# Latent attention phase: alternating halves of the turned-probability buffers in the short sequence, and a new order of transposes, weighing, preparation and output-weight splits on three engines

A Trainium2 kernel in raw Bass, reviewed for correctness before it was run.

## The reference

~~~python
import math
import jax, jax.numpy as jnp
from jax import lax
import numpy as np
D_MODEL = 1024
BATCH = 1
SEQ = 512
DEPTH = 1
DEC_BATCH = 1
DEC_SEQ = 1024
PAST_LEN = 128
H_RET = 8
DK_RET = 64
DV_RET = 64
RET_CHUNK = 128
H_MLA = 4
MLA_Q_RANK = 256
MLA_KV_RANK = 128
MLA_NOPE = 128
MLA_ROPE = 64
MLA_V = 128
Q_BLOCK = 128
ROPE_BASE = 10000.0
D_MIX = H_RET * DV_RET + H_MLA * MLA_V
D_IN = 2 * H_RET * DK_RET + 2 * H_RET * DV_RET + MLA_Q_RANK + MLA_KV_RANK + MLA_ROPE
N_GROUPS = 4
EXPERTS_PER_GROUP = 8
N_EXPERTS = N_GROUPS * EXPERTS_PER_GROUP
TOP_K = 2
D_EXPERT = 512
MOE_BLOCK = 128
EPS = 1e-6
kernel_name = 'hymba_retnet_mla_hmoe_encoder'
def _rmsnorm(x, g):
    xf = x.astype(jnp.float32)
    y = xf * lax.rsqrt(jnp.mean(xf * xf, axis=-1, keepdims=True) + EPS)
    return (y * g.astype(jnp.float32)).astype(x.dtype)
def _rope_tables(seq, dim):
    inv = 1.0 / (ROPE_BASE ** (jnp.arange(0, dim, 2, dtype=jnp.float32) / dim))
    ang = jnp.arange(seq, dtype=jnp.float32)[:, None] * inv[None, :]
    return jnp.cos(ang), jnp.sin(ang)
def _apply_rope(x, cos, sin):
    half = x.shape[-1] // 2
    xf = x.astype(jnp.float32)
    x1, x2 = xf[..., :half], xf[..., half:]
    c = cos[None, :, None, :]
    s = sin[None, :, None, :]
    return jnp.concatenate([x1 * c - x2 * s, x2 * c + x1 * s], axis=-1).astype(x.dtype)
def _excl_scan(s_chunks, decay_c, reverse):
    def step(carry, s_n):
        return carry * decay_c[None, :, None, None] + s_n, carry
    _, out = lax.scan(step, jnp.zeros_like(s_chunks[0]), s_chunks, reverse=reverse)
    return out
def _retention_bidir(q, k, v, log_decay):
    B, S, H, dk = q.shape
    dv = v.shape[-1]
    C = RET_CHUNK
    N = S // C
    lg = -jnp.exp(log_decay.astype(jnp.float32))
    lf, lb = lg[0], lg[1]
    idx = jnp.arange(C, dtype=jnp.float32)
    diff = idx[:, None] - idx[None, :]
    d_f = jnp.where(diff >= 0, jnp.exp(lf[:, None, None] * jnp.maximum(diff, 0.0)), 0.0)
    d_b = jnp.where(diff < 0, jnp.exp(lb[:, None, None] * jnp.maximum(-diff, 0.0)), 0.0)
    dmat = d_f + d_b
    qc = q.reshape(B, N, C, H, dk)
    kc = k.reshape(B, N, C, H, dk)
    vc = v.reshape(B, N, C, H, dv)
    scores = jnp.einsum('bnihd,bnjhd->bnhij', qc, kc, preferred_element_type=jnp.float32) * dmat[None, None]
    intra = jnp.einsum('bnhij,bnjhe->bnihe', scores, vc.astype(jnp.float32))
    w_kf = jnp.exp(lf[None, :] * (C - 1 - idx)[:, None])
    w_kb = jnp.exp(lb[None, :] * idx[:, None])
    s_f = jnp.einsum('bnjhd,bnjhe->nbhde', kc * w_kf[None, None, :, :, None], vc.astype(jnp.float32))
    s_b = jnp.einsum('bnjhd,bnjhe->nbhde', kc * w_kb[None, None, :, :, None], vc.astype(jnp.float32))
    st_f = _excl_scan(s_f, jnp.exp(lf * C), reverse=False)
    st_b = _excl_scan(s_b, jnp.exp(lb * C), reverse=True)
    q_f = qc * jnp.exp(lf[None, :] * (idx + 1.0)[:, None])[None, None, :, :, None]
    q_b = qc * jnp.exp(lb[None, :] * (C - idx)[:, None])[None, None, :, :, None]
    inter = jnp.einsum('bnihd,nbhde->bnihe', q_f, st_f) + jnp.einsum('bnihd,nbhde->bnihe', q_b, st_b)
    return (intra + inter).reshape(B, S, H, dv)
def _mla_attention(qn, qr, kn, kr, v):
    B, S, H, dn = qn.shape
    dr = qr.shape[-1]
    dv = v.shape[-1]
    nq = S // Q_BLOCK
    scale = (dn + dr) ** -0.5
    qn_b = qn.reshape(B, nq, Q_BLOCK, H, dn).swapaxes(0, 1)
    qr_b = qr.reshape(B, nq, Q_BLOCK, H, dr).swapaxes(0, 1)
    def attend(args):
        qnb, qrb = args
        s = (jnp.einsum('bqhd,bkhd->bhqk', qnb, kn, preferred_element_type=jnp.float32)
             + jnp.einsum('bqhr,bkr->bhqk', qrb, kr, preferred_element_type=jnp.float32)) * scale
        p = jax.nn.softmax(s, axis=-1)
        return jnp.einsum('bhqk,bkhd->bqhd', p.astype(v.dtype), v)
    o = lax.map(attend, (qn_b, qr_b))
    return o.swapaxes(0, 1).reshape(B, S, H * dv)
def _hier_moe(h, w_rg, w_re, w_g, w_u, w_d):
    B, S, D = h.shape
    T = B * S
    xt = h.reshape(T, D)
    pg = jax.nn.softmax(jnp.einsum('td,dg->tg', xt, w_rg, preferred_element_type=jnp.float32), axis=-1)
    g_sel = jnp.argmax(pg, axis=-1)
    p_sel = jnp.take_along_axis(pg, g_sel[:, None], axis=1)
    le = jnp.einsum('td,de->te', xt, w_re, preferred_element_type=jnp.float32).reshape(T, N_GROUPS, EXPERTS_PER_GROUP)
    le_sel = jnp.take_along_axis(le, g_sel[:, None, None], axis=1)[:, 0]
    pe = jax.nn.softmax(le_sel, axis=-1)
    top_p, top_i = lax.top_k(pe, TOP_K)
    top_p = top_p / jnp.sum(top_p, axis=-1, keepdims=True)
    gate = p_sel * top_p
    eid = g_sel[:, None] * EXPERTS_PER_GROUP + top_i
    A = T * TOP_K
    flat_e = eid.reshape(A)
    flat_tok = jnp.repeat(jnp.arange(T, dtype=jnp.int32), TOP_K)
    flat_w = gate.reshape(A)
    order = jnp.argsort(flat_e)
    se = flat_e[order]
    counts = jnp.bincount(flat_e, length=N_EXPERTS)
    starts = jnp.cumsum(counts) - counts
    pcounts = (counts + MOE_BLOCK - 1) // MOE_BLOCK * MOE_BLOCK
    pends = jnp.cumsum(pcounts)
    pstarts = pends - pcounts
    dest = pstarts[se] + (jnp.arange(A, dtype=jnp.int32) - starts[se])
    P = (A + MOE_BLOCK - 1) // MOE_BLOCK * MOE_BLOCK + N_EXPERTS * MOE_BLOCK
    nb = P // MOE_BLOCK
    tok_sorted = flat_tok[order]
    x_pad = jnp.zeros((P, D), h.dtype).at[dest].set(xt[tok_sorted])
    blk_e = jnp.minimum(jnp.searchsorted(pends, jnp.arange(nb, dtype=pends.dtype) * MOE_BLOCK, side='right'), N_EXPERTS - 1)
    def expert_block(args):
        xb, e = args
        return (jax.nn.silu(xb @ w_g[e]) * (xb @ w_u[e])) @ w_d[e]
    y_pad = lax.map(expert_block, (x_pad.reshape(nb, MOE_BLOCK, D), blk_e)).reshape(P, D)
    contrib = (y_pad[dest] * flat_w[order][:, None]).astype(h.dtype)
    y = jnp.zeros((T, D), h.dtype).at[tok_sorted].add(contrib)
    return y.reshape(B, S, D)
def _layer(x, g_mix, w_in, ret_log_decay, ret_gn_g, mla_q_norm_g, w_q_up, mla_kv_norm_g, w_kv_up,
           w_out, g_ffn, w_router_group, w_router_expert, w_exp_gate, w_exp_up, w_exp_down):
    B, S, _ = x.shape
    h = _rmsnorm(x, g_mix)
    proj = jnp.einsum('bsd,de->bse', h, w_in)
    sizes = [H_RET * DK_RET, H_RET * DK_RET, H_RET * DV_RET, H_RET * DV_RET, MLA_Q_RANK, MLA_KV_RANK, MLA_ROPE]
    cuts = []
    acc = 0
    for sz in sizes[:-1]:
        acc += sz
        cuts.append(acc)
    rq, rk, rv, rg, cq, ckv, kr = jnp.split(proj, cuts, axis=-1)
    cos_r, sin_r = _rope_tables(S, DK_RET)
    q = _apply_rope(rq.reshape(B, S, H_RET, DK_RET), cos_r, sin_r)
    k = _apply_rope(rk.reshape(B, S, H_RET, DK_RET), cos_r, sin_r) * (DK_RET ** -0.5)
    v = rv.reshape(B, S, H_RET, DV_RET)
    ret = _retention_bidir(q, k, v, ret_log_decay)
    mu = jnp.mean(ret, axis=-1, keepdims=True)
    var = jnp.mean(jnp.square(ret - mu), axis=-1, keepdims=True)
    ret = ((ret - mu) * lax.rsqrt(var + EPS)).reshape(B, S, H_RET * DV_RET) * ret_gn_g.astype(jnp.float32)
    ret_out = (jax.nn.silu(rg.astype(jnp.float32)) * ret).astype(x.dtype)
    cos_m, sin_m = _rope_tables(S, MLA_ROPE)
    qh = jnp.einsum('bsr,re->bse', _rmsnorm(cq, mla_q_norm_g), w_q_up).reshape(B, S, H_MLA, MLA_NOPE + MLA_ROPE)
    qn = qh[..., :MLA_NOPE]
    qr = _apply_rope(qh[..., MLA_NOPE:], cos_m, sin_m)
    kvh = jnp.einsum('bsr,re->bse', _rmsnorm(ckv, mla_kv_norm_g), w_kv_up).reshape(B, S, H_MLA, MLA_NOPE + MLA_V)
    kn = kvh[..., :MLA_NOPE]
    vm = kvh[..., MLA_NOPE:]
    krr = _apply_rope(kr.reshape(B, S, 1, MLA_ROPE), cos_m, sin_m)[:, :, 0]
    mla_out = _mla_attention(qn, qr, kn, krr, vm)
    mix = jnp.concatenate([ret_out, mla_out], axis=-1)
    x = x + jnp.einsum('bse,ed->bsd', mix, w_out)
    x = x + _hier_moe(_rmsnorm(x, g_ffn), w_router_group, w_router_expert, w_exp_gate, w_exp_up, w_exp_down)
    return x
def setup_inputs(seed: int = 0) -> dict:
    key = jax.random.key(seed)
    ks = jax.random.split(key, 20)
    f32 = jnp.float32
    nrm = lambda k, shape, scale: jax.random.normal(k, shape, f32) * scale
    base_decay = -(5.0 + jnp.arange(H_RET, dtype=f32)) * math.log(2.0)
    return {
        'x_prompt': nrm(ks[0], (BATCH, SEQ, D_MODEL), 1.0),
        'x_sample': nrm(ks[1], (DEC_BATCH, DEC_SEQ, D_MODEL), 1.0),
        'g_mix': 1.0 + nrm(ks[2], (DEPTH, D_MODEL), 0.01),
        'w_in': nrm(ks[3], (DEPTH, D_MODEL, D_IN), D_MODEL ** -0.5),
        'ret_log_decay': base_decay[None, None, :] + nrm(ks[4], (DEPTH, 2, H_RET), 0.1),
        'ret_gn_g': 1.0 + nrm(ks[5], (DEPTH, H_RET * DV_RET), 0.01),
        'mla_q_norm_g': 1.0 + nrm(ks[6], (DEPTH, MLA_Q_RANK), 0.01),
        'w_q_up': nrm(ks[7], (DEPTH, MLA_Q_RANK, H_MLA * (MLA_NOPE + MLA_ROPE)), MLA_Q_RANK ** -0.5),
        'mla_kv_norm_g': 1.0 + nrm(ks[8], (DEPTH, MLA_KV_RANK), 0.01),
        'w_kv_up': nrm(ks[9], (DEPTH, MLA_KV_RANK, H_MLA * (MLA_NOPE + MLA_V)), MLA_KV_RANK ** -0.5),
        'w_out': nrm(ks[10], (DEPTH, D_MIX, D_MODEL), D_MIX ** -0.5),
        'g_ffn': 1.0 + nrm(ks[11], (DEPTH, D_MODEL), 0.01),
        'w_router_group': nrm(ks[12], (DEPTH, D_MODEL, N_GROUPS), D_MODEL ** -0.5),
        'w_router_expert': nrm(ks[13], (DEPTH, D_MODEL, N_EXPERTS), D_MODEL ** -0.5),
        'w_exp_gate': nrm(ks[14], (DEPTH, N_EXPERTS, D_MODEL, D_EXPERT), D_MODEL ** -0.5),
        'w_exp_up': nrm(ks[15], (DEPTH, N_EXPERTS, D_MODEL, D_EXPERT), D_MODEL ** -0.5),
        'w_exp_down': nrm(ks[16], (DEPTH, N_EXPERTS, D_EXPERT, D_MODEL), D_EXPERT ** -0.5),
        'g_final': 1.0 + nrm(ks[17], (D_MODEL,), 0.01),
    }
def reference(x_prompt, x_sample, g_mix, w_in, ret_log_decay, ret_gn_g, mla_q_norm_g, w_q_up,
              mla_kv_norm_g, w_kv_up, w_out, g_ffn, w_router_group, w_router_expert,
              w_exp_gate, w_exp_up, w_exp_down, g_final):
    def trunk(x):
        for l in range(DEPTH):
            x = _layer(x, g_mix[l], w_in[l], ret_log_decay[l], ret_gn_g[l], mla_q_norm_g[l], w_q_up[l],
                       mla_kv_norm_g[l], w_kv_up[l], w_out[l], g_ffn[l], w_router_group[l],
                       w_router_expert[l], w_exp_gate[l], w_exp_up[l], w_exp_down[l])
        return _rmsnorm(x, g_final)
    y_prompt = trunk(x_prompt)
    y_sample = trunk(x_sample)
    return (y_prompt, y_sample)
_drawn_inputs = setup_inputs
def setup_inputs(seed=0):
    import zlib
    import numpy as np
    out = dict(_drawn_inputs(seed))
    spreads = {}
    factors = {'g_mix': 3.03,
     'ret_gn_g': 5.763,
     'mla_q_norm_g': 8.0,
     'mla_kv_norm_g': 7.256,
     'g_ffn': 3.097,
     'g_final': 5.744}
    for name, (base, spread) in spreads.items():
        noise = np.random.default_rng([zlib.crc32(name.encode()), seed]).standard_normal(out[name].shape)
        drawn = base * np.exp(spread * noise) if base else spread * noise
        out[name] = __import__('jax').numpy.asarray(drawn.astype(out[name].dtype))
    for name, factor in factors.items():
        out[name] = (out[name] * factor).astype(out[name].dtype)
    return out
~~~

## The kernel before

This version passed the check below.

Parts that the change does not touch are left out, as marked.

~~~python
from contextlib import ExitStack
import numpy as np
import concourse.bass as bass
from concourse import mybir
F32 = mybir.dt.float32
F32R = mybir.dt.float32r
BF16 = mybir.dt.bfloat16
I32 = mybir.dt.int32
U32 = mybir.dt.uint32
ALU = mybir.AluOpType
ACT = mybir.ActivationFunctionType
AX = mybir.AxisListType
P = 128
D = 1024
KD = D // P
SEQS = ((0, 4), (4, 8))
TILES = 12
TOK = TILES * P
HR, DR = 8, 64
RW = HR * DR
HM, NOPE, ROPE, VD = 4, 128, 64, 128
QRANK, KVRANK = 256, 128
CW = QRANK + KVRANK + ROPE
D_IN = 4 * RW + CW
EPS = 1e-6
M_KT, M_V, M_CT = 0, 512, 1024
M_W = 1536
W_QN, W_KT, W_VT, W_QR, W_CAT = 0, 1024, 1536, 2048, 2560
class Steps:
# ... lines 30 to 40 left out
    def chain(self, ins):
        self.done(ins)
        self.settle()
def pairs(eng, tiles, body):
    for half in (0, 1):
        body(0, half, False)
# ... lines 47 to 64 left out
def phase_sem(nc, sems, name):
    sems.append(nc.alloc_semaphore(name))
    return sems[-1]
SPACE_WORDS = 36504
class Space:
    KEYS, WORK, Q_HI, Q_LO, VALUES = 0, 8192, 12288, 17920, 14336
    ST, PARTS, TABS, KV, TURNED_HI, TURNED_LO = 14336, 18944, 19968, 23040, 25088, 29184
    ROPE, IDENT, ABSORB, SMALL = 33280, 34816, 34944, 36480
# ... lines 73 to 82 left out
def phase_project(nc, block, sems, space, lat, x_all, x_turned_all, w_in, g_mix, g_q, g_kv, rope, ident_d, log_decay, gn_g, dist_d, index_d, span_d,
                  mid, mixT, w_cat):
    shared, absorb, ident = space.shared, space.absorb, space.ident
    with ExitStack() as ctx:
# ... lines 87 to 89 left out
        N = TILES
        NST = 6
        HW = DR // 2
# ... lines 93 to 138 left out
        V, K, Q, C, G = range(5)
        COLS = {Q: (0, RW), K: (RW, RW), V: (2 * RW, RW), G: (3 * RW, RW), C: (4 * RW, CW)}
        SLOT = {K: 2, V: 1, Q: 0, G: 2, C: 1}
# ... lines 142 to 175 left out
        TAIL = sum(1 for step in scan_steps if step[0] == N - 1)
# ... lines 177 to 181 left out
        def _(sp):
# ... lines 183 to 200 left out
            def load_kv(t):
# ... lines 202 to 204 left out
                else:
                    sp.wait_ge(s_o, t - 1)
                sp.dma_start(kv[:, t % 2, :], mid[t][:, 0:1024]).then_inc(s_kv[t % 2], 16)
            load_x(0)
# ... lines 209 to 226 left out
            for t in range(N):
                if t == 4:
                    sp.wait_ge(s_o, 3)
                    sp.dma_start(absorb, w_cat[:, 0:W_VT]).then_inc(lat.s_absorb, 16)
                if t + 2 < N:
# ... lines 232 to 244 left out
        def _(pool):
# ... lines 246 to 249 left out
            pool.dma_start(spans, span_d).then_inc(s_tabs, 16)
            pool.dma_start(index[:], index_d).then_inc(s_tabs, 16)
            pool.dma_start(rate[:].rearrange("p a h -> p (a h)"),
                           log_decay.rearrange("a h -> (a h)").partition_broadcast(P)).then_inc(s_tabs, 16)
# ... lines 254 to 292 left out
        def take_last(act):
            act.wait_ge(s_rt, N)
            act.wait_ge(s_rst, 16 * (N - 1))
            nc.scalar.copy(retT, pO[:]).then_inc(s_rtev, 1)
        def bank_of_turned(pe):
            pe.wait_ge(s_rtev, N - 1)
# ... lines 299 to 301 left out
        def _(pe):
# ... lines 303 to 341 left out
            def outputs(t):
# ... lines 343 to 350 left out
                for h in range(HR):
# ... lines 352 to 356 left out
                    for a in range(2):
                        ins = pe.matmul(out[a], qs[:, h, half[a]], st[t][:, h, :], start=False, stop=True)
                ins.then_inc(s_o, 1)
            def turn(t):
                pe.wait_ge(s_ret, t + 1)
# ... lines 362 to 437 left out
        def _(act):
            def hi_of_x(n):
# ... lines 440 to 442 left out
                elif n > N + 1:
                    act.wait_ge(s_pg, n - 1 - N)
                nc.scalar.copy(xT_hi[:, n % 2, :], x_turned).then_inc(s_hi, 1)
            def split_w(m):
                k, _, hi, _, raw = piece(m)
# ... lines 448 to 473 left out
            def take_keys(t):
                act.wait_ge(s_kt, t + 1)
                if t >= 2:
                    act.wait_ge(s_kvst[t % 2], 16 * (t // 2))
                nc.scalar.copy(kv[:, t % 2, 0:512], pT[:]).then_inc(s_ktev, 1)
            def take_own(t):
                act.wait_ge(s_own, t + 1)
# ... lines 481 to 501 left out
            def latent_norm(t):
# ... lines 503 to 511 left out
                nc.scalar.activation(croot[:, 1:2], cssq[:, 1:2], ACT.Sqrt, bias=eps[:, 0:1],
                                     scale=1.0 / KVRANK).then_inc(s_croot, 1)
            def take_turned(t):
                act.wait_ge(s_rt, t + 1)
                if t:
                    act.wait_ge(s_rst, 16 * t)
                else:
                    act.wait_ge(s_wlo, 5 * KD)
                nc.scalar.copy(retT, pT[:]).then_inc(s_rtev, 1)
            def take_queries(t, r):
                act.wait_ge(s_qt, 2 * t + r + 1)
                if t:
                    act.wait_ge(s_ps, t)
                    act.wait_ge(s_qs, 2 * t)
                nc.scalar.copy(qd[:, 4 * r:4 * r + 4, :].rearrange("p h i -> p (h i)"), pT[:]).then_inc(s_qd, 1)
            def square_out(t):
                act.wait_ge(s_o, t + 1)
                if t:
                    act.wait_ge(s_rt, t)
# ... lines 531 to 543 left out
            def take_latent(t):
                act.wait_ge(s_ct, t + 1)
                if t:
                    act.wait_ge(s_cst, 16 * t)
                nc.scalar.copy(ct[:], pT[:]).then_inc(s_ctev, 1)
            act.wait_ge(s_const, 32)
            act.wait_ge(s_eps, 1)
# ... lines 551 to 604 left out
        def _(dve):
# ... lines 606 to 705 left out
            def decayed(t, odd):
                dve.wait_ge(s_ps, t + 1)
                dve.wait_ge(s_wk, 2)
                if t:
                    dve.wait_ge(s_o, t)
                else:
                    dve.wait_ge(s_wlo, 5 * KD)
                nc.vector.tensor_tensor(sc[:, odd].rearrange("p a i -> p (a i)"), pP[odd][:],
                                        dmat[:, odd].rearrange("p a i -> p (a i)"), ALU.mult).then_inc(s_sc, 1)
            def weigh_queries(t, r):
                dve.wait_ge(s_qd, 2 * t + r + 1)
                if t:
                    dve.wait_ge(s_o, t)
                else:
                    dve.wait_ge(s_own, N)
# ... lines 721 to 775 left out
            for first, tiles in SEQS:
                nc.vector.memset(st[first][0:DR], 0.0)
                nc.vector.memset(st[first + tiles - 1][DR:P], 0.0).then_inc(s_zero, 1)
            dve.wait_ge(s_zero, 2)
            dve.wait_ge(s_tabs, 160)
# ... lines 781 to 827 left out
OUT_HI = ((15, 18), (16, 19), (11, 3), (0, 1), (2, 4), (14, 17), (26, 27), (10, 30))
OUT_LO = ((21, 24), (22, 25), (13, 8), (5, 6), (7, 9), (20, 23), (29, 28), (12, 31))
# ... lines 830 to 832 left out
SCALE = float(NOPE + ROPE) ** -0.5
class Latent:
# ... lines 835 to 854 left out
    def upper_absorb(self, act):
        act.wait_ge(self.s_absorb, 16)
        self.nc.scalar.copy(self.w_hi[:, 0:W_VT], self.absorb).then_inc(self.s_whi, 1)
    def upper_rest(self, act):
        act.wait_ge(self.s_w, 16)
# ... lines 860 to 874 left out
    def upper_tile(self, act, t):
# ... lines 876 to 878 left out
        self.nc.scalar.copy(self.cq_hi[:, :, cols], x3[:, 0:2, :])
        self.nc.scalar.copy(self.key_hi[:, :, cols], x3[:, 2:4, :]).then_inc(self.s_chi, 1)
    def lower_tile(self, pool, t):
        pool.wait_ge(self.s_chi, t + 1)
# ... lines 883 to 890 left out
def phase_latent(nc, block, sems, space, lat, w_out, mixT, turn_last, take_last, bank_of_turned, bank_of_outputs):
    with ExitStack() as ctx:
# ... lines 893 to 904 left out
        qr = [shared[:, 13312:16384].rearrange("p (h s) -> p h s", h=2),
              rounded("c_qr", Space.TABS, 2 * TOK).rearrange("p (h s) -> p h s", h=2)]
        pT3_hi, pT3_lo = (rounded(name, first, 4096).rearrange("p (k s) -> p k s", k=8)
                          for name, first in (("c_pT_hi", Space.TURNED_HI), ("c_pT_lo", Space.TURNED_LO)))
        rot_flat = words("c_rot", Space.KV, 2048)
        rot = rot_flat.rearrange("p (a t h d) -> p a t h d", a=2, t=2, h=HM)
        oT = [words("c_oT0", Space.KEYS + 4 * TOK + 1536, 512), words("c_oT1", Space.VALUES + 2 * TOK, 512)]
        nmax, total, share = (words(name, Space.SMALL + 8 * i, 2) for i, name in enumerate(("c_nmax", "c_total", "c_share")))
        part1, part2 = (absorb[:, i * 512:(i + 1) * 512].rearrange("p (t h d) -> p t h d", t=2, h=HM) for i in range(2))
        o_raw = [absorb[:, 0:1024], rot_flat[:, 0:1024]]
        p_sb = [work[:, i * 1024:(i + 1) * 1024] for i in range(2)]
# ... lines 916 to 927 left out
        s_f, s_fhi, s_flo = sem("f"), sem("fhi"), sem("flo")
        s_s, s_peak, s_exp, s_share, s_pn = sem("s"), sem("peak"), sem("exp"), sem("share"), sem("pn")
        s_pt, s_phi, s_plo = sem("pt"), sem("phi"), sem("plo")
        s_o, s_oev, s_ost = sem("o"), sem("oev"), [sem("ost0"), sem("ost1")]
        groups = [(0, h, 0) for h in range(HM)] + [(1, h, b) for h in range(HM) for b in (1, 2)]
        NG_ = len(groups)
        units = [(s, h, b, j) for s, h, b in groups for j in range(4)]
        NU = len(units)
        halves = [SEQS[s][1] // 4 for s, _, _, _ in units]
        done = [sum(halves[:u]) for u in range(NU + 1)]
        def banks(u):
            return [0, 1] if halves[u] == 2 else [u % 2]
        def bank_free(u, i):
            for v in range(u - 1, -1, -1):
                if banks(u)[i] in banks(v):
                    return done[v] + banks(v).index(banks(u)[i]) + 1
            return 0
        weighed = [sum(2 if s else 1 for s, _, _ in groups[:g]) for g in range(NG_ + 1)]
        def q_bank(g):
            return ps[g // 2][:, (g % 2) * 512:(g % 2 + 1) * 512] if g < HM else side[g - HM] if g < HM + 2 else pz[:]
        def v_bank(i):
            return side[0] if i == 1 else pz
        def r_bank(n):
            return (po[:], pz[:], side[0], side[1], side[0], side[1])[n]
        def turned(n, half):
            if n < 2:
                return pt[:, half * 512:(half + 1) * 512]
            return pz[:] if half == 0 else side[n % 2]
        @block.sync
        def _(sp):
            def load_out(i):
                if i < 2:
                    sp.wait_ge(s_rot, 6)
                    sp.wait_ge(s_a, 12)
                else:
                    sp.wait_ge(s_olo, i - 1)
                first = RW + i * P if i < HM else (i - HM) * P
                sp.dma_start(o_raw[i % 2], w_out[first:first + P, :]).then_inc(s_oraw[i % 2], 16)
            def keep_out(g):
# ... lines 967 to 1000 left out
        def _(pe):
# ... lines 1002 to 1079 left out
            def scores(u):
                s, h, b, j = units[u]
                g = u // 4
                first, tiles = SEQS[s]
                if u >= 2:
                    pe.wait_ge(s_exp, u - 1)
                pe.wait_ge(s_qlo, g + 2 if u == 17 else g + 1)
                pe.wait_ge(s_aev, 4 if s == 0 else 12)
                pe.wait_ge(s_clo, first + tiles)
                pe.wait_ge(s_zero, 1)
                q, qcols = slice(j * P, (j + 1) * P), slice(b * 512 + j * P, b * 512 + (j + 1) * P)
                for c in range(tiles // 4):
                    out = ps[u % 2][:, c * 512:(c + 1) * 512]
                    k = slice(first * P + c * 512, first * P + (c + 1) * 512)
                    three_passes(pe, out, q_hi[:, g % 4, q], q_lo[:, g % 4, q], key_hi[:, 0, k], key_lo[:, 0, k],
                                 True, False)
                    pe.matmul(out, qr[h // 2][:, h % 2, qcols], key_hi[:, 1, k], start=False, stop=False)
                    ins = pe.matmul(out, qr[h // 2][:, h % 2, qcols], key_lo[:, 1, k], start=False, stop=True)
                ins.then_inc(s_s, 1)
            def transposes(u, part):
                pe.wait_ge(s_pn, u + 1)
                for i, c in list(enumerate(banks(u)))[part]:
                    if bank_free(u, i):
                        pe.wait_ge(s_plo, bank_free(u, i))
                    else:
                        pe.wait_ge(s_aev, 4)
                    for k in range(4):
                        ins = pe.transpose(pt[:, c * 512 + k * P:c * 512 + (k + 1) * P],
                                           pn_sb[u % 2][:, (4 * i + k) * P:(4 * i + k + 1) * P], ident[:])
                    ins.then_inc(s_pt, 1)
            def weigh(g, part):
                s, h, b = groups[g]
                first, tiles = SEQS[s]
                pe.wait_ge(s_plo, done[4 * g + 4])
                if g:
                    pe.wait_ge(s_oev, g)
                else:
                    pe.wait_ge(s_turn, 1)
                pe.wait_ge(s_vlo, 1 if s == 0 else 3)
                for k in range(4 * part, 4 * part + 4):
                    ins = three_passes(pe, po[:], v_hi[:, first + k, :], v_lo[:, first + k, :],
                                       pT3_hi[:, k, :], pT3_lo[:, k, :], k == 0, k == tiles - 1)
                ins.then_inc(s_o, 1)
            def weigh_last(pair):
                first, tiles = SEQS[groups[NG_ - 1][0]]
                pe.wait_ge(s_plo, done[NU - 2 + 2 * pair])
                pe.wait_ge(s_oev, NG_ - 1)
                cols = slice(256 * pair, 256 * (pair + 1))
                for k in range(tiles):
                    ins = three_passes(pe, po[:, cols], v_hi[:, first + k, :], v_lo[:, first + k, :],
                                       pT3_hi[:, k, cols], pT3_lo[:, k, cols], k == 0, k == tiles - 1)
                ins.then_inc(s_o, 1)
            def prepare(u):
                if u in (0, 1):
                    rotary(u + 2)
                elif u in (3, 5, 7, 9):
                    turn((u + 1) // 2)
                elif u in (4, 6):
                    rotary(u // 2 + 2)
                elif u in (10, 11):
# ... lines 1140 to 1151 left out
            pe.wait_ge(s_wlo, 1)
            for h in range(HM):
                for k in range(2):
                    c0, n0 = (2 * h + k) * P, W_QN + h * 256 + k * P
# ... lines 1156 to 1161 left out
            bank_of_turned(pe)
            values(0)
            values(1)
            queries(0)
            rotary(1)
            queries(1)
            turn_last(pe)
            queries(2)
            queries(3)
            turn(0)
            turn(1)
            scores(0)
            scores(1)
            for u in range(NU):
                if u + 2 < NU:
                    scores(u + 2)
                if u % 4 == 0:
                    aside(u)
                if u >= 4 and u % 4 == 0:
                    weigh(u // 4 - 1, 0)
                transposes(u, slice(0, 1))
                if u > 4 * HM and u % 4 == 0:
                    aside(u + 1)
                    weigh(u // 4 - 1, 1)
                transposes(u, slice(1, 2))
                prepare(u)
                if u == NU - 2:
                    weigh_last(0)
            weigh_last(1)
        @block.scalar
        def _(act):
            def take_m(c):
                act.wait_ge(s_m, c + 1)
                nc.scalar.activation(m_hi[:, c * 512:(c + 1) * 512], pt[:, c * 512:(c + 1) * 512], ACT.Copy,
                                     scale=SCALE).then_inc(s_mhi, 1)
            def take_values(b):
                act.wait_ge(s_v, 2 * b + 1)
                nc.scalar.copy(v_hi[:, 4 * b:4 * b + 4, :].rearrange("p t d -> p (t d)"),
                               v_bank(2 * b)[:]).then_inc(s_vhi, 1)
            def take_queries(g):
                act.wait_ge(s_q, g + 1)
                if g >= 4:
                    act.wait_ge(s_s, 4 * (g - 3))
                nc.scalar.copy(q_hi[:, g % 4, :], q_bank(g)).then_inc(s_qhi, 1)
            def rot_hi(n):
                act.wait_ge(s_rot, n + 1)
                x = rot[:, n % 2, :, :, DR:2 * DR].rearrange("p t h d -> p (t h) d")
                nc.scalar.copy(rot[:, n % 2, :, :, 0:DR].rearrange("p t h d -> p (t h) d").bitcast(F32R),
                               x).then_inc(s_rhi, 1)
            def take_turned(n):
                for half in range(2):
                    act.wait_ge(s_a, 2 * n + half + 1)
                    nc.scalar.copy(qr[half][:, :, 2 * n * P:2 * (n + 1) * P],
                                   turned(n, half).rearrange("p (h i) -> p h i", h=2)).then_inc(s_aev, 1)
            def split_out(h):
                act.wait_ge(s_oraw[h % 2], 16 * (h // 2 + 1))
                if h:
                    act.wait_ge(s_f, 2 * h)
                else:
                    act.wait_ge(s_m, 2)
                nc.scalar.copy(w_hi[:, 0:1024], o_raw[h % 2]).then_inc(s_ohi, 1)
            def split_mix(k):
                act.wait_ge(s_oraw[k % 2], 16 * (k // 2 + 3))
                act.wait_ge(s_q, 11 if k == 0 else 12)
                if k >= 2:
                    act.wait_ge(s_f, 8)
                for c in range(2):
                    ins = nc.scalar.copy(out_piece(shared, OUT_HI, k, c), o_raw[k % 2][:, c * 512:(c + 1) * 512])
                ins.then_inc(s_ohi, 1)
            def take_fold(h, c):
                act.wait_ge(s_f, 2 * h + c + 1)
                act.wait_ge(s_rot, 6)
                act.wait_ge(s_s, (0, 0, 24, 32)[h])
                nc.scalar.copy(out_piece(shared, OUT_HI, HM + h, c), pz[:]).then_inc(s_fhi, 1)
            def expo(u):
                S = SEQS[units[u][0]][1] * P
                act.wait_ge(s_peak, u + 1)
                if u >= 2:
                    act.wait_ge(s_pn, u - 1)
                else:
                    act.wait_ge(s_wlo, 2)
                one = slice(u % 2, u % 2 + 1)
                nc.scalar.activation(p_sb[u % 2][:, 0:S], ps[u % 2][:, 0:S], ACT.Exp, bias=nmax[:, one],
                                     accum_out=total[:, one]).then_inc(s_exp, 1)
            def take_hi(u, part):
                g, j = u // 4, u % 4
                for i, c in list(enumerate(banks(u)))[part]:
                    act.wait_ge(s_pt, done[u] + i + 1)
                    if g:
                        act.wait_ge(s_o, weighed[g] - (1 if g > HM and i == 0 else 0))
                    nc.scalar.copy(pT3_hi[:, 4 * i:4 * i + 4, j * P:(j + 1) * P],
                                   pt[:, c * 512:(c + 1) * 512].rearrange("p (k i) -> p k i", k=4)
                                   ).then_inc(s_phi, 1)
            def take_out(g):
                act.wait_ge(s_o, weighed[g + 1])
                if g >= 2:
                    act.wait_ge(s_ost[g % 2], 16 * (g // 2))
                nc.scalar.copy(oT[g % 2], po[:]).then_inc(s_oev, 1)
            def prepare(u):
                if u == 0:
                    split_tile(8)
                elif u == 1:
                    split_tile(9)
                    rot_hi(2)
                elif u == 3:
                    rot_hi(3)
                    take_turned(2)
                elif u == 4:
                    split_tile(10)
                elif u == 5:
                    split_tile(11)
                    rot_hi(4)
                    take_turned(3)
                elif u == 7:
                    rot_hi(5)
                    take_turned(4)
                elif u == 9:
                    take_turned(5)
                elif u in (10, 11):
                    take_queries(u - 6)
                elif u in (12, 14):
                    take_values(u // 2 - 5)
                if u in (14, 22, 30, 38):
                    split_out(u // 8 - 1)
                elif u in (39, 42):
                    split_mix((39, 42).index(u))
            def aside(u):
                if u % 4 == 0 and 20 <= u <= 40:
                    take_queries(u // 4 + 1)
                elif u % 4 == 1 and 21 <= u <= 41:
                    take_fold((u - 17) // 8, (u - 17) // 4 % 2)
                elif u == 16:
                    take_fold(0, 0)
                elif u == 44:
                    take_fold(3, 1)
            def split_tile(t):
                lat.upper_tile(act, t)
            take_m(0)
            take_m(1)
            split_tile(2)
            split_tile(3)
            take_values(0)
            take_queries(0)
            rot_hi(0)
            take_queries(1)
            take_last(act)
            take_queries(2)
            take_queries(3)
            rot_hi(1)
            split_tile(4)
            split_tile(5)
            take_turned(0)
            take_turned(1)
            split_tile(6)
            split_tile(7)
            expo(0)
            for u in range(NU):
                if u + 1 < NU:
                    expo(u + 1)
                if u % 4 == 0:
                    aside(u)
                take_hi(u, slice(0, 1))
                if u > 4 * HM and u % 4 == 0:
                    aside(u + 1)
                if u >= 4 and u % 4 == 0:
                    take_out(u // 4 - 1)
                take_hi(u, slice(1, 2))
                prepare(u)
            split_mix(2)
            split_mix(3)
            take_out(NG_ - 1)
        @block.vector
        def _(dve):
            def take_m(c):
                cols = slice(c * 512, (c + 1) * 512)
                dve.wait_ge(s_mhi, c + 1)
                nc.vector.scalar_tensor_tensor(out=m_lo[:, cols], in0=pt[:, cols], scalar=SCALE,
                                               in1=m_hi[:, cols].bitcast(F32), op0=ALU.mult,
                                               op1=ALU.subtract).then_inc(s_mlo, 1)
            def take_values(b):
                dve.wait_ge(s_v, 2 * b + 2)
                nc.vector.tensor_copy(v_lo[:, 4 * b:4 * b + 4, :].rearrange("p t d -> p (t d)"),
                                      v_bank(2 * b + 1)[:]).then_inc(s_vlo, 1)
            def take_queries(g):
                dve.wait_ge(s_qhi, g + 1)
                nc.vector.tensor_tensor(q_lo[:, g % 4, :], q_bank(g), q_hi[:, g % 4, :].bitcast(F32),
                                        ALU.subtract).then_inc(s_qlo, 1)
            def rotate(n):
# ... lines 1350 to 1354 left out
                if n:
                    dve.wait_ge(s_rot, n)
                x4 = r_bank(n).rearrange("p (t h d) -> p t h d", t=2, h=HM)
                hw = DR // 2
                turn = angles[:, 2 * n:2 * n + 2]
                cos, sin = (turn[:, :, a, :].unsqueeze(2).broadcast_to([P, 2, HM, DR]) for a in range(2))
                nc.vector.tensor_tensor(part1, x4, cos, ALU.mult)
                nc.vector.tensor_tensor(part2[:, :, :, 0:hw], x4[:, :, :, hw:DR], sin[:, :, :, 0:hw], ALU.mult)
# ... lines 1363 to 1366 left out
            def rot_lo(n):
                dve.wait_ge(s_rhi, n + 1)
                hi, lo = (rot[:, n % 2, :, :, a * DR:(a + 1) * DR] for a in range(2))
                nc.vector.tensor_tensor(lo, lo, hi, ALU.subtract).then_inc(s_rlo, 1)
            def split_out(h):
                dve.wait_ge(s_ohi, h + 1)
                nc.vector.tensor_tensor(w_lo[:, 0:1024], o_raw[h % 2], w_hi[:, 0:1024].bitcast(F32),
                                        ALU.subtract).then_inc(s_olo, 1)
            def split_mix(k):
                dve.wait_ge(s_ohi, HM + k + 1)
                for c in range(2):
                    ins = nc.vector.tensor_tensor(out_piece(shared, OUT_LO, k, c), o_raw[k % 2][:, c * 512:(c + 1) * 512],
                                                  out_piece(shared, OUT_HI, k, c).bitcast(F32), ALU.subtract)
                ins.then_inc(s_olo, 1)
            def take_fold(h, c):
                dve.wait_ge(s_fhi, 2 * h + c + 1)
                nc.vector.tensor_tensor(out_piece(shared, OUT_LO, HM + h, c), pz[:],
                                        out_piece(shared, OUT_HI, HM + h, c).bitcast(F32), ALU.subtract).then_inc(s_flo, 1)
            def peak(u):
                S = SEQS[units[u][0]][1] * P
                dve.wait_ge(s_s, u + 1)
                nc.vector.tensor_reduce(nmax[:, u % 2:u % 2 + 1], ps[u % 2][:, 0:S], AX.X, ALU.max,
                                        negate=True).then_inc(s_peak, 1)
            def normalize(u):
                S = SEQS[units[u][0]][1] * P
                one = slice(u % 2, u % 2 + 1)
                dve.wait_ge(s_exp, u + 1)
                nc.vector.reciprocal(share[:, one], total[:, one]).then_inc(s_share, 1)
                dve.wait_ge(s_share, u + 1)
                if u >= 2:
                    dve.wait_ge(s_pt, done[u - 1])
                nc.vector.tensor_scalar(pn_sb[u % 2][:, 0:S], p_sb[u % 2][:, 0:S], share[:, one], None,
                                        ALU.mult).then_inc(s_pn, 1)
            def take_lo(u):
                j = u % 4
                if u == 4 * HM:
                    dve.wait_ge(lat.s_rst, 16 * TILES)
                for i, c in enumerate(banks(u)):
                    dve.wait_ge(s_phi, done[u] + i + 1)
                    nc.vector.tensor_tensor(pT3_lo[:, 4 * i:4 * i + 4, j * P:(j + 1) * P],
                                            pt[:, c * 512:(c + 1) * 512].rearrange("p (k i) -> p k i", k=4),
                                            pT3_hi[:, 4 * i:4 * i + 4, j * P:(j + 1) * P].bitcast(F32),
                                            ALU.subtract).then_inc(s_plo, 1)
            def prepare(u):
                if u == 1:
                    rotate(2)
                elif u == 2:
                    rot_lo(2)
                elif u == 3:
                    rotate(3)
                elif u == 4:
                    rot_lo(3)
                elif u == 5:
                    rotate(4)
                elif u == 6:
                    rot_lo(4)
                elif u == 7:
                    rotate(5)
                elif u == 8:
                    rot_lo(5)
                elif u in (10, 11):
                    take_queries(u - 6)
                elif u in (13, 15):
                    take_values(u // 2 - 5)
                elif u % 4 == 0 and 20 <= u <= 40:
                    take_queries(u // 4 + 1)
                if u % 4 == 0 and 16 <= u <= 44:
                    take_fold((u - 16) // 8, (u - 16) // 4 % 2)
                if u in (14, 22, 30, 38):
                    split_out(u // 8 - 1)
                elif u in (39, 42):
                    split_mix((39, 42).index(u))
            take_m(0)
            take_m(1)
            rotate(0)
            take_values(0)
            take_queries(0)
            rot_lo(0)
            take_queries(1)
            rotate(1)
            take_queries(2)
            take_queries(3)
            rot_lo(1)
            dve.wait_ge(lat.s_cst, 16 * TILES)
            peak(0)
            peak(1)
            for u in range(NU):
                normalize(u)
                if u:
                    take_lo(u - 1)
                if u + 2 < NU:
                    peak(u + 2)
                prepare(u)
            take_lo(NU - 1)
            split_mix(2)
            split_mix(3)
NE, NG, EPG = 32, 4, 8
FE = 512
ROWS = TILES * P
MORE = 2 * ROWS // (P + 1)
AHEAD = 5
EARLY = 3
NBLK = NE + MORE + AHEAD
NEVER = 1.0e30
NOWHERE = 1 << 20
def raw_span(j):
    return slice(2048 * (j % 2), 2048 * (j % 2 + 1))
KB = 1024
SHARED_WORDS, SPLIT_WORDS, PLAIN_WORDS = 16384, 11264, 25536
class Map:
    def __init__(self, arena, start):
        self.arena, self.next = arena, start
    def at(self, shape, dt, offset):
        count = 1
        for n in shape[1:]:
# ... lines 1482 to 1491 left out
    def add(self, shape, dt=F32):
# ... lines 1493 to 1496 left out
        self.next += (count * (2 if dt == BF16 else 4) + 31) // 32 * 32
        return self.at(shape, dt, offset)
class Experts:
    def __init__(self, shared, split, plain, even_lo, odd_gate, odd_rest, x_late, sem):
# ... lines 1501 to 1507 left out
        place = Map(plain, 84 * KB)
        self.raw = [[place.at([P, 4096], F32, 16 * m * KB) for m in range(3)],
                    [odd_gate, odd_rest[:, 0:4096], odd_rest[:, 4096:8192]]]
        self.y_sb = [place.at([P, D], F32, (48 + 4 * i) * KB) for i in range(2)]
        self.xg = [place.at([P, D], F32, (56 + 4 * i) * KB) for i in range(2)]
        self.act_g, self.h_sb = place.at([P, FE], F32, 80 * KB), place.at([P, FE], F32, 82 * KB)
# ... lines 1514 to 1535 left out
    def upper(self, eng, m, r, half):
        eng.wait_ge(self.s_raw[half][m], 16 * (r + 1))
        eng.wait_ge(self.used(m), 2 * r + half)
        eng.copy(self.w_hi[m], self.raw[half][m][:, 0:4096]).then_inc(self.s_whi[m], 1)
    def lower(self, eng, m, r, half):
        eng.wait_ge(self.s_whi[m], 2 * r + half + 1)
        eng.tensor_tensor(self.w_lo[half][m], self.raw[half][m][:, 0:4096], self.w_hi[m].bitcast(F32),
                          ALU.subtract).then_inc(self.s_wlo[m], 1)
def phase_mix(nc, block, sems, shared, split, plain, acc, ex, mixT, x_all, g_ffn, w_rg, w_re, ident_d, route_d, blocks_d, x_mid,
              h_rows, table, s_tick, s_tock, w_exp):
    with ExitStack() as ctx:
# ... lines 1547 to 1732 left out
        def _(act):
            def split(t, r, half):
                act.wait_ge(s_in[half], 16 * (r + 1))
                act.wait_ge(s_po, t - 1 if not isinstance(t, int) else max(0, t - 1))
                nc.scalar.copy(mT_hi[:, half, :], mx[:, half, :]).then_inc(s_mhi, 1)
            split(0, 0, 0)
            split(1, 0, 1)
            act.wait_ge(s_init, 1)
            def take_turned(t):
                for b in range(2):
                    act.wait_ge(s_ht, 2 * t + b + 1)
                    act.wait_ge(s_r, t)
                    nc.scalar.copy(hT[:, b * 512:(b + 1) * 512], pt[:, b * 512:(b + 1) * 512]).then_inc(s_htev, 1)
            def tile(r, half, last):
                t = 2 * r + half
# ... lines 1748 to 1884 left out
def phase_experts(nc, block, sems, split, plain, acc, ex, w_exp, h_rows, table, s_tick, x_mid, g_final, out, s_normed, count_blocks,
                  enter_last, entered):
    KF = FE // P
    with ExitStack() as ctx:
# ... lines 1889 to 1977 left out
        def _(pool):
            x_rows = x_mid.rearrange("t p n -> (t p) n")
            by_place = table.rearrange("(r x) a -> r (x a)", x=NE)
            def gather_rows(half, index):
                pool.indirect_dma_start(out=xg[half][:], out_offset=None, in_=h_rows,
                                        in_offset=bass.IndirectOffsetOnAxis(ap=index, axis=0),
                                        bounds_check=ROWS - 1, oob_is_err=False).then_inc(s_xg[half], 16)
            def add_rows(n, half, index):
                pool.wait_ge(s_ya, n + 1)
                pool.wait_ge(s_yd, n + 1)
# ... lines 1988 to 2144 left out
        def _(act):
            def split(j, r, half):
                ex.upper(nc.scalar, j, r, half)
            def rows_hi(n):
                for b in range(2):
                    act.wait_ge(s_xt, 2 * n + b + 1)
                    nc.scalar.copy(xT_hi[:, b * 512:(b + 1) * 512], px[:, b * 512:(b + 1) * 512]).then_inc(s_xhi, 1)
            def take_y(n, r, half):
                act.wait_ge(s_y, n + 1)
# ... lines 2154 to 2157 left out
            def late(r, half, first):
# ... lines 2159 to 2161 left out
                if not first:
                    act.wait_ge(s_y, n)
                nc.scalar.copy(hT_hi[:], ph[:]).then_inc(s_hhi, 1)
            def step(r, half, final):
                n = 2 * r + half
# ... lines 2167 to 2192 left out
            for i, t in enumerate(order):
                if i == EARLY:
                    act.wait_ge(s_ht, 2 * last + 2)
                    nc.scalar.copy(hT_whole[:], ph[:]).then_inc(s_hhi, 1)
                    take_y(2 * last, last, 0)
                act.wait_ge(s_xmid[t // 2], 16)
# ... lines 2199 to 2307 left out
WEIGHTS = {"g_mix": "g_mix", "w_in": "w_in", "log_decay": "ret_log_decay", "gn_g": "ret_gn_g",
# ... lines 2309 to 2317 left out
def build(nc, d, out):
    def scratch(name, shape, dt=F32):
        return nc.dram_tensor("s_" + name, shape, dt, kind="Internal").ap()
# ... lines 2321 to 2325 left out
    with ExitStack() as ctx:
        s_tick, s_tock = (ctx.enter_context(nc.semaphore(n)) for n in ("tick", "tock"))
        shared_base = (nc.sbuf_base + 31) // 32 * 32
        shared = ctx.enter_context(nc.sbuf_tensor("shared", [P, SHARED_WORDS], F32R))
        with ExitStack() as first:
            sems = phase_sems(nc, first)
            base = (nc.sbuf_base + 31) // 32 * 32
            first.enter_context(nc.sbuf_tensor("space", [P, SPACE_WORDS + 16], F32))
            space = Space(nc, base, shared, first.enter_context(nc.psum_tensor("pa", [P, 4096], F32)))
# ... lines 2335 to 2343 left out
        split = ctx.enter_context(nc.sbuf_tensor("split", [P, SPLIT_WORDS], F32R))
        plain_base = (nc.sbuf_base + 31) // 32 * 32
        plain = ctx.enter_context(nc.sbuf_tensor("plain", [P, PLAIN_WORDS], F32))
# ... lines 2347 to 2351 left out
        acc = ctx.enter_context(nc.psum_tensor("acc", [P, 4096], F32))
# ... lines 2353 to 2358 left out
def kernel(**inputs):
# ... lines 2360 to 2368 left out
    d = {name[3:]: nc.dram_tensor(name, a.shape, mybir.dt.from_np(a.dtype), kind="ExternalInput").ap()
         for name, a in arrays.items()}
    out = nc.dram_tensor("out", (TILES, P, D), F32, kind="ExternalOutput").ap()
# ... lines 2372 to 2377 left out
~~~

## The change

The short sequence fills only four of the eight key slots of `pT3_hi` and `pT3_lo`, so its groups now alternate between the lower and the upper half. The next group's turned probabilities can then be taken while the previous group is still being weighed, and the tensor engine can run its transposes before `weigh`. Side work (`prepare`) moves ahead of the transposes, `take_turned` moves ahead of `rot_hi`, and the output-weight splits move into the gaps between the two halves of a unit. The waits follow the new slot schedule through `slot` and `slot_read`.

~~~diff
--- before.py
+++ after.py
@@ -942,8 +942,12 @@
                 if banks(u)[i] in banks(v):
                     return done[v] + banks(v).index(banks(u)[i]) + 1
             return 0
         weighed = [sum(2 if s else 1 for s, _, _ in groups[:g]) for g in range(NG_ + 1)]
+        def slot(g, i):
+            return 4 * (g % 2) if g < HM else 4 * i
+        def slot_read(g):
+            return weighed[g - 1] if 2 <= g < HM else weighed[g] if g >= HM else 0
         def q_bank(g):
             return ps[g // 2][:, (g % 2) * 512:(g % 2 + 1) * 512] if g < HM else side[g - HM] if g < HM + 2 else pz[:]
         def v_bank(i):
             return side[0] if i == 1 else pz
@@ -1108,8 +1112,9 @@
                                            pn_sb[u % 2][:, (4 * i + k) * P:(4 * i + k + 1) * P], ident[:])
                     ins.then_inc(s_pt, 1)
             def weigh(g, part):
                 s, h, b = groups[g]
+                at = slot(g, 0)
                 first, tiles = SEQS[s]
                 pe.wait_ge(s_plo, done[4 * g + 4])
                 if g:
                     pe.wait_ge(s_oev, g)
@@ -1117,9 +1122,9 @@
                     pe.wait_ge(s_turn, 1)
                 pe.wait_ge(s_vlo, 1 if s == 0 else 3)
                 for k in range(4 * part, 4 * part + 4):
                     ins = three_passes(pe, po[:], v_hi[:, first + k, :], v_lo[:, first + k, :],
-                                       pT3_hi[:, k, :], pT3_lo[:, k, :], k == 0, k == tiles - 1)
+                                       pT3_hi[:, at + k, :], pT3_lo[:, at + k, :], k == 0, k == tiles - 1)
                 ins.then_inc(s_o, 1)
             def weigh_last(pair):
                 first, tiles = SEQS[groups[NG_ - 1][0]]
                 pe.wait_ge(s_plo, done[NU - 2 + 2 * pair])
@@ -1176,16 +1181,18 @@
                 if u + 2 < NU:
                     scores(u + 2)
                 if u % 4 == 0:
                     aside(u)
-                if u >= 4 and u % 4 == 0:
+                if u > 4 * HM and u % 4 == 0:
                     weigh(u // 4 - 1, 0)
+                prepare(u)
                 transposes(u, slice(0, 1))
                 if u > 4 * HM and u % 4 == 0:
                     aside(u + 1)
                     weigh(u // 4 - 1, 1)
                 transposes(u, slice(1, 2))
-                prepare(u)
+                if 4 <= u <= 4 * HM and u % 4 == 0:
+                    weigh(u // 4 - 1, 0)
                 if u == NU - 2:
                     weigh_last(0)
             weigh_last(1)
         @block.scalar
@@ -1246,11 +1253,12 @@
             def take_hi(u, part):
                 g, j = u // 4, u % 4
                 for i, c in list(enumerate(banks(u)))[part]:
                     act.wait_ge(s_pt, done[u] + i + 1)
-                    if g:
-                        act.wait_ge(s_o, weighed[g] - (1 if g > HM and i == 0 else 0))
-                    nc.scalar.copy(pT3_hi[:, 4 * i:4 * i + 4, j * P:(j + 1) * P],
+                    if slot_read(g):
+                        act.wait_ge(s_o, slot_read(g) - (1 if g > HM and i == 0 else 0))
+                    at = slot(g, i)
+                    nc.scalar.copy(pT3_hi[:, at:at + 4, j * P:(j + 1) * P],
                                    pt[:, c * 512:(c + 1) * 512].rearrange("p (k i) -> p k i", k=4)
                                    ).then_inc(s_phi, 1)
             def take_out(g):
                 act.wait_ge(s_o, weighed[g + 1])
@@ -1263,29 +1271,34 @@
                 elif u == 1:
                     split_tile(9)
                     rot_hi(2)
                 elif u == 3:
+                    take_turned(2)
                     rot_hi(3)
-                    take_turned(2)
                 elif u == 4:
                     split_tile(10)
                 elif u == 5:
+                    take_turned(3)
                     split_tile(11)
                     rot_hi(4)
-                    take_turned(3)
                 elif u == 7:
+                    take_turned(4)
                     rot_hi(5)
-                    take_turned(4)
                 elif u == 9:
                     take_turned(5)
                 elif u in (10, 11):
                     take_queries(u - 6)
                 elif u in (12, 14):
                     take_values(u // 2 - 5)
-                if u in (14, 22, 30, 38):
+                if u == 14:
+                    split_out(0)
+                elif u == NU - 2:
+                    split_mix(2)
+            def between(u):
+                if u in (20, 28, 36):
                     split_out(u // 8 - 1)
-                elif u in (39, 42):
-                    split_mix((39, 42).index(u))
+                elif u in (40, 44):
+                    split_mix(u // 4 - 10)
             def aside(u):
                 if u % 4 == 0 and 20 <= u <= 40:
                     take_queries(u // 4 + 1)
                 elif u % 4 == 1 and 21 <= u <= 41:
@@ -1322,13 +1335,13 @@
                     aside(u)
                 take_hi(u, slice(0, 1))
                 if u > 4 * HM and u % 4 == 0:
                     aside(u + 1)
+                    between(u)
                 if u >= 4 and u % 4 == 0:
                     take_out(u // 4 - 1)
                 take_hi(u, slice(1, 2))
                 prepare(u)
-            split_mix(2)
             split_mix(3)
             take_out(NG_ - 1)
         @block.vector
         def _(dve):
@@ -1398,16 +1411,24 @@
                 nc.vector.tensor_scalar(pn_sb[u % 2][:, 0:S], p_sb[u % 2][:, 0:S], share[:, one], None,
                                         ALU.mult).then_inc(s_pn, 1)
             def take_lo(u):
                 j = u % 4
-                if u == 4 * HM:
+                if u == 4:
                     dve.wait_ge(lat.s_rst, 16 * TILES)
                 for i, c in enumerate(banks(u)):
+                    if i:
+                        between(u)
                     dve.wait_ge(s_phi, done[u] + i + 1)
-                    nc.vector.tensor_tensor(pT3_lo[:, 4 * i:4 * i + 4, j * P:(j + 1) * P],
+                    at = slot(u // 4, i)
+                    nc.vector.tensor_tensor(pT3_lo[:, at:at + 4, j * P:(j + 1) * P],
                                             pt[:, c * 512:(c + 1) * 512].rearrange("p (k i) -> p k i", k=4),
-                                            pT3_hi[:, 4 * i:4 * i + 4, j * P:(j + 1) * P].bitcast(F32),
+                                            pT3_hi[:, at:at + 4, j * P:(j + 1) * P].bitcast(F32),
                                             ALU.subtract).then_inc(s_plo, 1)
+            def between(u):
+                if u in (20, 28, 36):
+                    split_out(u // 8 - 1)
+                elif u in (40, 44):
+                    split_mix(u // 4 - 10)
             def prepare(u):
                 if u == 1:
                     rotate(2)
                 elif u == 2:
@@ -1431,12 +1452,10 @@
                 elif u % 4 == 0 and 20 <= u <= 40:
                     take_queries(u // 4 + 1)
                 if u % 4 == 0 and 16 <= u <= 44:
                     take_fold((u - 16) // 8, (u - 16) // 4 % 2)
-                if u in (14, 22, 30, 38):
-                    split_out(u // 8 - 1)
-                elif u in (39, 42):
-                    split_mix((39, 42).index(u))
+                if u == 14:
+                    split_out(0)
             take_m(0)
             take_m(1)
             rotate(0)
             take_values(0)
@@ -1456,10 +1475,10 @@
                     take_lo(u - 1)
                 if u + 2 < NU:
                     peak(u + 2)
                 prepare(u)
+            split_mix(2)
             take_lo(NU - 1)
-            split_mix(2)
             split_mix(3)
 NE, NG, EPG = 32, 4, 8
 FE = 512
 ROWS = TILES * P
~~~

## The check

The check is the build for the chip, then a run in the instruction-level simulator with its race detector on. The run must end, and the outputs must be finite and agree with the reference within bounds. The ways it can end:

A. it passes
B. a data race: two accesses to the same memory (SBUF, PSUM or DRAM) that nothing orders, a PSUM bank conflict among them
C. a semaphore race: a wait that different increments can meet, or an increment or clear that is not ordered with a wait and can change what the wait sees
D. deadlock or hang: instructions wait on each other for ever, whether the build finds the cycle, the simulator stops, or the run times out
E. NaN or inf turns up in an output or on the way
F. wrong values: finite, but they differ from the reference by more than the check allows
G. a read of memory that was never written or still holds another tile's data, or an access out of bounds
H. the build refuses the kernel: no space, an operand or instruction that the hardware rules do not allow, or a check of the builder such as low-precision accumulation
I. the chip stops the program with an error

## The review, before the run

Numbers used: 12 groups and 48 units. `done[u]` is u up to 16, then 16+2(u-16). `weighed` is 0,1,2,3,4,6,…,20.

**Slots of pT3.** Groups 0 to 3 use slots 0, 4, 0, 4.
- Group 2 overwrites what `weigh(0)` read, and `slot_read(2)` = `weighed[1]` = 1. Group 3 waits for 2, which is `weigh(1)`.
- Group 4 uses both halves and waits for 4, so `weigh(2)` and `weigh(3)` are both done. Later groups keep the old `weighed[g]`, less one for the first half.
- Groups 0 and 1 need no wait. The DVE write of `pT3_lo` follows through `s_phi`.
- Reader and writers agree: `weigh` reads `at + k`, and `take_hi` and `take_lo` write `at:at + 4`. `weigh_last` reads from 0, as `slot(11, i)` gives.

**First use of the upper halves.** This moves from unit 16 to unit 4.
- The wait on `lat.s_rst` for 192 moves with it, before the first write of `pT3_lo[:, 4:8]`.
- ACT writes `pT3_hi[:, 4:8]` after `s_pt`, which follows `s_pn`, so earlier PE and DVE work is ordered. The old ACT write there had no direct `s_rst` wait either, which suggests `retT` lies in the LO area.
- The staging of late latent tiles could only hurt if it lay there. The offset `4 * TOK + 1536` of `oT0` leaves exactly three 512-word tiles beside the keys, a likelier home.
- `take_last` precedes the loop, so the last store needs nothing from DVE trip 5, unless hidden SP code puts it after `load_out`.

**PE order at u = 4, 8, 12, 16.** Transposes now precede `weigh`.
- At 16 the transposes need `s_plo` 15 and 16, from `take_lo(14)` and `take_lo(15)`. `weigh(3)` needs 16 and `s_oev` 3, from `take_out(2)` in ACT trip 12.
- ACT's `take_hi(16)` waits for `s_o` 4, and nothing ahead of `weigh(3)` on PE waits for that copy. There is no cycle.
- At 20 and beyond, `weigh(…, 0)` still precedes the transposes, so `s_o` reaches 5 before `take_hi(20)` needs it.

**prepare before transposes.**
- `turn(2)` at 3 needs `rot_lo(2)` from DVE trip 2. `turn(3)` at 5 needs `rot_lo(3)` from trip 4 and `rot_hi(3)` from ACT trip 3. `turn(4)` and `turn(5)` follow the same pattern.
- `rotary(4)` needs tiles 8 and 9, split in ACT trips 0 and 1. `rotary(5)` at 6 needs tile 11, split in trip 5.
- Each producer needs transposes of earlier units only.
- Putting `take_turned(n)` before `rot_hi(n+1)` releases pz and the side banks earlier; its `turn(n)` depends on the earlier `rot_hi(n)`.

**Splits.** ACT order is 14, 20, 28, 36, 40, 44, 46, end, and DVE takes the same order.
- `split_out(1)` waits for `s_f` 2. `fold(0,1)` runs at `aside(21)`, before it. Splits 2 and 3 find 4 and 6 the same way.
- DVE's `between(u)` runs in `take_lo(u)` after the first bank. ACT's split sits between its two `take_hi` halves and does not need DVE's second half.
- `split_mix(2)` at 46 needs `s_f` 8, from `aside(44)`, and `load_out(6)`, which needs `s_olo` 5 from DVE trip 41.

**Least trust: the SP order, not shown and not changed.** `split_out(2)` now comes before `take_out(6)`. It would deadlock if `load_out(2)` were queued behind `keep_out(6)`; likewise `load_out(3)` behind `keep_out(8)`. Those loads are free after units 14 and about 21, so a late position is unlikely. The later mix splits stay before the `take_out` that would unblock SP.

**PSUM.** Bank reuse in `pt` still waits for `s_plo` by `bank_free`. `po` waits for `s_oev`. The skill's PSUM page calls for guarding by bank, and these waits do so.

**Numerics and build.** Products, shapes and dtypes are unchanged; the slot views stay four by 128.

Chances: A 86%, B 4%, C 1%, D 5%, E 1%, F 1%, G 1%, H 1%, I 0%.

Forecast: A

## The result

The version passed the check.

## An earlier try

An earlier version of this change failed with a data race:

~~~text
RaceCondition: Single-core race (core 0)
WRITE(c_pT_lo_5056) without proper synchronization with prior op READ(a_late5_87) that updates c_rst to 192, but this WRITE only waited on c_rst >= 176. The prior op is SDMA packets on SWDGE queue 0 (qPoolDynamic) engines 0,1,2,3,4,5,6,7,8,9,10,11,12,13,14,15 (#45 on engine 0).
Prior Instruction I-466 :  PL DMACopy wait:S[a_rtev]>=12 out=[dt.float32@s_mixT_set+1441792:[[1024, 128], [1, 512]]] in=[dt.float32@a_late5_87_set:[[512, 128], [1, 512]]] queue=qPoolDynamic mode=Copy oob_is_err=True cce_op=AluOpType.bypass single_packet=False ant_dge_precooked=False  update:S[c_rst]+=16
Current Instruction I-7676 : DVE TensorTensor wait:S[c_phi]>=5 out=[dt.float32r@c_pT_lo_5056_set+2048:[[4096, 128], [512, 4], [1, 128]]] in=[dt.float32@pa_set+2048:[[4096, 128], [1, 512]], dt.float32@c_pT_hi_5055_set+2048:[[4096, 128], [512, 4], [1, 128]]] op=AluOpType.subtract  update:S[c_plo]++1
~~~

From that version to this one:

~~~diff
--- before.py
+++ after.py
@@ -1406,19 +1406,19 @@
                 dve.wait_ge(s_exp, u + 1)
                 nc.vector.reciprocal(share[:, one], total[:, one]).then_inc(s_share, 1)
                 dve.wait_ge(s_share, u + 1)
                 if u >= 2:
                     dve.wait_ge(s_pt, done[u - 1])
                 nc.vector.tensor_scalar(pn_sb[u % 2][:, 0:S], p_sb[u % 2][:, 0:S], share[:, one], None,
                                         ALU.mult).then_inc(s_pn, 1)
             def take_lo(u):
                 j = u % 4
-                if u == 4 * HM:
+                if u == 4:
                     dve.wait_ge(lat.s_rst, 16 * TILES)
                 for i, c in enumerate(banks(u)):
                     if i:
                         between(u)
                     dve.wait_ge(s_phi, done[u] + i + 1)
                     at = slot(u // 4, i)
                     nc.vector.tensor_tensor(pT3_lo[:, at:at + 4, j * P:(j + 1) * P],
                                             pt[:, c * 512:(c + 1) * 512].rearrange("p (k i) -> p k i", k=4),
                                             pT3_hi[:, at:at + 4, j * P:(j + 1) * P].bitcast(F32),
~~~

## Which parts matter

Each of these was run through the same check:

- the change without its part at lines 1121 to 1182 (from `pT3_hi[:, k, :], pT3_lo[:, k, :], k == 0, k == tiles - 1)`) of the kernel before: deadlocked ("DeadlockException: Deadlock detected! / simulate(): machine quiescent with 12 timeline(s) still parked — deadlock: /   core 0 I-5093: parked on SemWait { wait: SyncWait { sync_type: semaphore, id: 222, ant_name: Some("c_oev"), wait_mode: sem_ge_imm, wait_value: Some(1), wait_reg: None }, receive_overhead_ns: 0 }")
- the change without its part at lines 1187 to 1268 (from `prepare(u)`) of the kernel before: failed with a data race ("PsumBankConflict: PSUM bank conflict (core 0): Activation READ(pa) and the earlier PE WRITE(pa) both use PSUM bank 6, partitions 0-31, and nothing orders them: the earlier instruction is PE instruction #2554 and engine Activation is only synchronized with PE instructions through #2550. Two engines may not access one 2048-byte PSUM bank within the same 32-partition quadrant at the same time, reads included and whether or not their bytes overlap (here partitions 0-127 on PE and 0-127 on Activation): the bank is one single-ported RAM per partition and the h")

## Why

**The last `retT` store and the upper half of `pT3_lo`.** This place is settled by a run.
- With `slot`, group 1 writes slots 4 to 7. Its first `take_lo` is `u == 4`, so `s_phi` must reach `done[4] + 0 + 1` = 5. That is the `c_phi` >= 5 of the failing write in the earlier try, and its output offset of 2048 words is slot 4 times 512.
- Until then the upper half was first written at unit 16, and the `s_rst` wait stood there. The earlier try kept `if u == 4 * HM:`, so the write came twelve units ahead of its guard.
- The highest count of that semaphore it had waited for was 176, the value `take_last` waits for through `16 * (N - 1)`. The last store, reading `a_late5`, raises the count to 192.
- The passing version differs from that try in the one line `if u == 4:`. The wait for `16 * TILES` = 192 now precedes the first write of the upper half, and later DVE writes inherit it by program order.

**Reuse of the slots.** Groups 0 to 3 use slots 0, 4, 0, 4.
- `slot_read(2)` is 1 and `slot_read(3)` is 2, so `weigh(0)` and `weigh(1)` are over before their slots are overwritten.
- ACT order says the same a second time: `take_out(0)` in trip 4 waits for `s_o` 1 before `take_hi(8)`, and `take_out(1)` in trip 8 waits for 2 before `take_hi(12)`.
- Group 4 fills both halves and waits for 4, which covers `weigh(3)` on slots 4 to 7.
- DVE inherits these waits through `s_phi`.
- The reader uses `at + k`. Had it kept `k`, `weigh(1)` would read group 0's slots, and `take_hi(8)`, which waits for `weigh(0)` but not for `weigh(1)`, could overwrite them during the read. That slip alone was not run.

**Transposes before `weigh`.** In PE trips 4, 8, 12 and 16 the transposes come first.
- They need `s_pn` from `normalize` of their own unit and `s_plo` from earlier units. At 16 they need `s_plo` 15 and 16, from `take_lo(14)` and `take_lo(15)`.
- `weigh(3)` needs `s_oev` 3, from `take_out(2)` in ACT trip 12. ACT's `take_hi(16, …)` waits for `weigh(3)`, and nothing PE does ahead of `weigh(3)` waits for that copy. No cycle closes.
- From unit 20 on `weigh(…, 0)` still leads, so the `- 1` for the first half stays right.

**The two runs with a part left out.** By the line numbers, each cuts through the move of PE's `prepare(u)`.
- Without lines 1121 to 1182 the old call is gone and the new one is not added, so PE never runs `turn(2)`. `weigh` is also called twice for groups 0 to 3 and ignores `at`. On ACT, `take_turned(2)` in trip 3 stands before `take_out(0)` in trip 4, the only increment that brings `s_oev` to 1. ACT parks at or before trip 3, and a wait for `c_oev` >= 1 is never met. The message does not name that waiter's engine.
- Without lines 1187 to 1268 `prepare(u)` is called twice per trip, `weigh` is not called for the short groups, and `take_hi` keeps its old slots and waits. The earlier message puts `pt` at word 2048, which is banks 4 and 5, so bank 6 is not `pt`. A repeated `turn` writing `pz` while `take_turned` reads it fits, but the bank of `pz` is not printed.

Neither run tests the slot schedule, the order of transposes and `weigh`, or the moved splits in isolation. For those, the support is the pass of the whole and the counts above. The SP order is left out and rests on the pass. No timing is shown.

## On a chip

The Trainium skill's PSUM page says that two engines accessing one bank and quadrant at the same time raise an error instead of waiting, ACT and DVE reads included; in the code `s_phi` orders the two reads of `pt`, so no new exposure is visible there. No chip run is shown, and whether the new order shortens the phase is open.

## The review in hindsight

The forecast was right. The step that decided it was the line on first use of the upper halves: it saw that first use moves from unit 16 to unit 4 and that the wait for 192 moves with it. The earlier try shows this was the dangerous place, and its message shows the source of the last store, `a_late5`, under `pT3_lo`, as the review guessed for `retT`.

The message also answers the reservation about "hidden SP code": the last store is issued from the Pool queue, in lines that are left out, so that doubt pointed at the wrong engine.

The slot paragraph is right, and it rests on `slot_read` alone. The `take_out` waits, which stand earlier on ACT, already give `s_o` 1 and 2 before `take_hi(8)` and `take_hi(12)`, a second ground that the review does not mention.

The place named as least trustworthy, the SP order, was harmless in the run.

## What to carry to other kernels

When a change makes a buffer region be used earlier, find every wait that guarded its old first use and move it to the new one; the earlier try failed on exactly this, waiting for 176 where the last store raises the count to 192. When several DMAs raise one semaphore, check that the wait that frees a source counts every DMA up to and including the one that reads it, and whether later DMAs in flight could fill that count early. When a call is moved within a loop, check that it still runs exactly once per trip on each engine: the runs with it missing and doubled ended in a deadlock and a bank conflict, though both mixed in other edits.
